# A change to a kernel

A Trainium2 kernel in raw Bass. Each change is traced through the code before it is run; then its result is given, and at the end why.

## The inputs

From the reference program:

~~~python
D_MODEL = 1024
BATCH = 1
SEQ = 256
DEPTH = 1
DEC_BATCH = 8
DEC_SEQ = 8
PAST_LEN = 2048
PAGE_SIZE = 128
SSD_D_INNER = D_MODEL
SSD_HEADDIM = 64
SSD_HEADS = SSD_D_INNER // SSD_HEADDIM
SSD_GROUPS = 2
SSD_STATE = 128
SSD_CONV = 4
SSD_CHUNK = 128
SSD_CONV_DIM = SSD_D_INNER + 2 * SSD_GROUPS * SSD_STATE
S5_WIDTH = D_MODEL
S5_GROUP = 16
S5_GROUPS = S5_WIDTH // S5_GROUP
S5_STATE = 64
IN_PROJ_SPLITS = (
    SSD_D_INNER,
    SSD_D_INNER + SSD_CONV_DIM,
    SSD_D_INNER + SSD_CONV_DIM + SSD_HEADS,
    SSD_D_INNER + SSD_CONV_DIM + SSD_HEADS + S5_WIDTH,
    SSD_D_INNER + SSD_CONV_DIM + SSD_HEADS + S5_WIDTH + D_MODEL,
)
IN_PROJ_DIM = SSD_D_INNER + SSD_CONV_DIM + SSD_HEADS + S5_WIDTH + 2 * D_MODEL
MEM_LEN = 256
MEM_HEADS = 4
MEM_HEAD_DIM = D_MODEL // MEM_HEADS
MOE_GROUPS = 4
MOE_EXPERTS_PER_GROUP = 8
MOE_TOP_K = 2
MOE_D_FF = D_MODEL // 2
NORM_EPS = 1e-6
kernel_name = 'hybrid_ssd_s5_memxattn_hmoe_step'
~~~

The reference program's inputs, by name, type and shape:

~~~text
x_prompt: float32 [1, 256, 1024]
x_sample: float32 [8, 8, 1024]
state_conv: float32 [1, 8, 3, 1536]
state_ssd: float32 [1, 8, 16, 64, 128]
state_s5_re: float32 [1, 8, 64, 64]
state_s5_im: float32 [1, 8, 64, 64]
cache_mem_k: float32 [1, 8, 256, 4, 256]
cache_mem_v: float32 [1, 8, 256, 4, 256]
mem_prompt: float32 [1, 256, 1024]
norm_mix_g: float32 [1, 1024]
w_in: float32 [1, 1024, 5648]
conv_w: float32 [1, 4, 1536]
conv_b: float32 [1, 1536]
ssd_dt_bias: float32 [1, 16]
ssd_a_log: float32 [1, 16]
ssd_d: float32 [1, 16]
ssd_norm_g: float32 [1, 1024]
w_ssd_branch: float32 [1, 1024, 1024]
s5_lambda_re: float32 [1, 64, 64]
s5_lambda_im: float32 [1, 64, 64]
s5_log_step: float32 [1, 64]
s5_b_re: float32 [1, 64, 64, 16]
s5_b_im: float32 [1, 64, 64, 16]
s5_c_re: float32 [1, 64, 16, 64]
s5_c_im: float32 [1, 64, 16, 64]
s5_d: float32 [1, 1024]
w_glu: float32 [1, 1024, 2048]
b_glu: float32 [1, 2048]
w_mix_out: float32 [1, 1024, 1024]
norm_mem_q_g: float32 [1, 1024]
norm_mem_kv_g: float32 [1, 1024]
w_mem_q: float32 [1, 1024, 1024]
w_mem_k: float32 [1, 1024, 1024]
w_mem_v: float32 [1, 1024, 1024]
w_mem_o: float32 [1, 1024, 1024]
norm_ffn_g: float32 [1, 1024]
w_router_group: float32 [1, 1024, 4]
b_router_group: float32 [1, 4]
w_router_expert: float32 [1, 1024, 32]
b_router_expert: float32 [1, 32]
w_exp_gate: float32 [1, 4, 8, 1024, 512]
w_exp_up: float32 [1, 4, 8, 1024, 512]
w_exp_down: float32 [1, 4, 8, 512, 1024]
norm_final_g: float32 [1024]
~~~

## The kernel

This version passes the check below. Parts that the changes do not touch are left out, as marked.

~~~python
from contextlib import ExitStack
import concourse.bass as bass
from concourse import mybir
F32 = mybir.dt.float32
F32R = mybir.dt.float32r
I32 = mybir.dt.int32
ACT = mybir.ActivationFunctionType
ALU = mybir.AluOpType
AX = mybir.AxisListType
P = 128
D = 1024
KT = D // P
NP, NS = 256, 64
T = NP + NS
NB, LS = 8, 8
ROWS = (128, 128, 64)
NC = 3
# ... lines 18 to 22 left out
NST = S5G * S5N // P
MEM, MH, MD = 256, 4, 256
# ... lines 25 to 29 left out
CH = 2048
RAW = 6
PAIR = 4
# ... lines 33 to 37 left out
RING = 6
STAT_SLOTS = 2
SPLIT_AT = 3 * 4096
Q = LS
NCK = T // Q
# ... lines 43 to 45 left out
V_MIX, V_SSD, V_Q, V_KV, V_FFN, V_D5, V_GLU, V_CW, V_CB = 0, 8, 16, 24, 32, 40, 48, 64, 112
BLOCKS = (
# ... lines 48 to 71 left out
    + [f"mv{m}" for m in range(4)]
)
LATE = {5: ["dtT"], 7: ["dt3"], 9: ["cs"]}
# ... lines 75 to 83 stand in the diff
    for m in range(CT):
        j += [f"xbc{m}"] + LATE.get(m, [])
    j += ["ye0", "yo0", "ye1", "yo1", "kk0", "kk1"]
    for ft in range(KT):
        j.append(f"fy{ft}")
# ... lines 89 to 109 left out
    j += [f"ga{m}" for m in range(4)] + ["ssy"]
    j += [f"ga{m}" for m in range(4, KT)] + [f"sb{m}" for m in range(KT)] + [f"gb{m}" for m in range(KT)]
    for h in range(2):
# ... lines 113 to 132 stand in the diff
    j += ["lg", "rk"]
    return j
PLAN = plan()
RB = 6
BANK = {job: (n % RB, n // RB) for n, job in enumerate(PLAN)}
assert len(BANK) == len(PLAN)
# ... lines 139 to 149 stand in the diff
def layer(nc, a, o):
    ctx = ExitStack()
    with ctx:
        def sb(name, shape, dt=F32):
            return ctx.enter_context(nc.sbuf_tensor(name, shape, dt))
        def sem(name):
            return ctx.enter_context(nc.semaphore(name))
        ring_at = (nc.sbuf_base + 31) // 32 * 32
        ring = sb("ring", [P, RING * 4096])
# ... lines 159 to 167 left out
        slots = [ring[:, 4096 * i:4096 * (i + 1)] for i in range(RING)]
        def w(at, *dims):
            n = 1
            for d in dims:
                n *= d
            v = work[:, at:at + n]
            return view(v, dims)
# ... lines 175 to 180 left out
        def view(v, dims):
            names = "abcd"[:len(dims)]
            if len(dims) == 1:
                return v
            kw = {names[i]: dims[i] for i in range(len(dims) - 1)}
            return v.rearrange(f"p ({' '.join(names)}) -> p {' '.join(names)}", **kw)
# ... lines 187 to 189 left out
        before = sb("before", [P, P])
# ... lines 191 to 211 left out
        ss = sb("ss", [P, 5])
# ... lines 213 to 220 left out
        psum = [ctx.enter_context(nc.psum_tensor(f"bank{i}", [P, 512], F32)) for i in range(8)]
# ... lines 222 to 226 left out
        def bank(job):
            return psum[BANK[job][0]]
        def got(eng, job):
            b, turn = BANK[job]
            eng.wait_ge(full[b], turn + 1)
        def done(eng, job):
            b, turn = BANK[job]
            eng.wait_ge(free[b], turn + 1)
        def emptied(ins, job):
            ins.then_inc(free[BANK[job][0]], 1)
# ... lines 237 to 241 left out
        def unit_of(name, half=0):
            return 2 * (BIDX[name] - SPLIT0) + half
        block = ctx.enter_context(nc.Block())
        xt = r(0, NC, D)
        hnT = w(0, KT, T)
        u5T = w(2560, Q, KT, NCK)
        kT = w(5120, KT, MEM)
        vm = w(7168, 2, D)
# ... lines 250 to 259 left out
        mnT = w(13056, KT, MEM)
# ... lines 261 to 266 left out
        memraw = view(ring[:, 21504:23552], (2, D))
# ... lines 268 to 275 left out
        bb = w(21760, 2, NST, S5K)
# ... lines 277 to 319 left out
        def op(at):
            return view(ops[at][:, :], (KT, T))
        hn_hi, hn_lo = op(18176), op(0)
        yb_hi, yb_lo = op(9216), op(13056)
        u5_hi, u5_lo = (view(ops[at][:, :], (Q, KT, NCK)) for at in (13056, 2560))
        mrg_hi, mrg_lo = op(0), op(15616)
        q_hi, q_lo = op(15360), op(0)
        ao_hi, ao_lo = op(0), op(15360)
# ... lines 328 to 340 stand in the diff
        pgT = w(3456, T)
        ysum = w(4608, D)
        tT = w(11008, KT, T)
        xhi, xlo = (view(xsplit[:, D * i:D * (i + 1)], (KT, P)) for i in range(2))
# ... lines 345 to 350 left out
        whi = [wsplit[:, 2 * CH * i:2 * CH * i + CH] for i in range(PAIR)]
        wlo = [wsplit[:, 2 * CH * i + CH:2 * CH * (i + 1)] for i in range(PAIR)]
# ... lines 353 to 361 left out
        def load_passes(eng):
            eng.wait_ge(s["npass"], 1)
            return eng.value_load(np_i[0:1, 0:1], min_val=1, max_val=NC)
        def squares(act, n0):
            for c in range(NC):
                R = ROWS[c]
                act.activation(hn2[0][0:R], h[0:R, c], ACT.Square, accum_out=ss[0:R, c:c + 1]).then_inc(s["ss"], 1)
                act.wait_ge(s["ss"], n0 + c + 1)
# ... lines 370 to 372 left out
        def _(sp):
            sp.dma_start(xt[:, 0:2, :], a["x_prompt"][0].rearrange("(c p) d -> p c d", p=P)).then_inc(s["ld_x"], 16)
            sp.dma_start(xt[0:NS, 2, :], a["x_sample"].rearrange("b l d -> (b l) d")).then_inc(s["ld_x"], 16)
            sp.dma_start(memraw, a["mem_prompt"][0].rearrange("(c p) d -> p c d", p=P)).then_inc(s["ld_mem"], 16)
            def load_block(n):
                name, weight, c0 = BLOCKS[n]
                m = n - STAT_SLOTS
                if m >= SPLIT0:
                    sp.wait_ge(s["wlo"], 2 * (m - SPLIT0) + 2)
                elif m >= 0:
                    got(sp, LAST[BLOCKS[m][0]])
                sp.dma_start(slots[n % STAT_SLOTS].rearrange("p (k n) -> p k n", k=KT), wblock(weight, c0)).then_inc(
# ... lines 385 to 390 stand in the diff
            load_block(1)
            for ri, name in enumerate(("state_s5_re", "state_s5_im")):
                small(st_nat[:, ri], a[name][0].rearrange("(r b) (s h) n -> (b s) r (h n)", r=2, h=2), "ld_s5")
            small(cv_nat[0:3 * NB], a["state_conv"][0].rearrange("b t n -> (b t) n"), "ld_s5")
            for ri, name in enumerate(("s5_c_re", "s5_c_im")):
                for h_ in range(2):
# ... lines 397 to 416 left out
            for t in range(KT):
# ... lines 418 to 422 left out
                if t >= 4:
                    sp.wait_ge(s[f"out_st{t % 4}"], 16 * (t // 4))
                sp.dma_start(hbuf[t % 4], a["state_ssd"][0].rearrange("b (t h) p n -> t (h p) b n", h=2)[t]).then_inc(
                    s[f"ld_st{t % 4}"], 16)
            for n in range(BIDX["ga1"], len(BLOCKS)):
                load_block(n)
                if BLOCKS[n][0] == "gb1":
# ... lines 430 to 448 stand in the diff
                sp.sem_inc(s[name], v)
            def load_chunk(g, skip, two, pos):
                x, part, half = CHUNKS[pos]
                slot, ex = pos % RAW, 2 * two + x
                if part < 2:
                    src = a[("w_exp_gate", "w_exp_up")[part]][0, skip:][bass.ds(g, 1), ex, 512 * half:512 * (half + 1)]
                else:
                    src = a["w_exp_down"][0, skip:][bass.ds(g, 1), ex, 256 * half:256 * (half + 1)]
                sp.dma_start(raw[slot].rearrange("p (k n) -> p k n", k=4 if part < 2 else 2),
                             src.rearrange("g (k p) f -> p (g k) f", p=P)).then_inc(raw_in[slot], 16)
# ... lines 459 to 467 left out
            npass = load_passes(sp)
# ... lines 469 to 473 left out
            sp.dma_start(gfin, a["norm_final_g"].rearrange("(a d) -> a d", a=1).to_broadcast([P, D])).then_inc(s["ld_fin"], 16)
        @block.gpsimd
        def _(pool):
            n = [0]
            def q(ins):
                n[0] += 1
                ins.then_inc(s["pool"], 1)
                pool.wait_ge(s["pool"], n[0])
# ... lines 482 to 553 left out
            pool.dma_start(o["ssdp"][0, 0].rearrange("(t h) p n -> (h p) t n", h=2), hlo).then_inc(s["out_hl"], 16)
# ... lines 555 to 564 left out
        def _(act):
            n = [0]
            def q(ins):
                n[0] += 1
                ins.then_inc(s["act"], 1)
                act.wait_ge(s["act"], n[0])
            def rows(dst, src, sem_):
                act.dma_start(dst, src).then_inc(s[sem_], 16)
# ... lines 573 to 582 left out
            def root(use, cols=slice(0, NC)):
                act.wait_ge(s["var"], use + 1)
                act.activation(rs0[:, cols], var[:, cols], ACT.Sqrt).then_inc(s["rs0"], 1)
            act.wait_ge(s["consts"], 1)
            act.wait_ge(s["ld_x"], 32)
            for c in range(NC):
                R = ROWS[c]
                act.activation(junk[0:R], xt[0:R, c], ACT.Square, accum_out=ss[0:R, c:c + 1]).then_inc(s["ss"], 1)
                act.wait_ge(s["ss"], c + 1)
            root(0)
            act.wait_ge(s["ld_mem"], 16)
# ... lines 594 to 600 stand in the diff
            act.activation(s5p[:, 3], s5p[:, 1], ACT.Exp).then_inc(s["s5c"], 1)
            act.activation(s5p[:, 0], s5p[:, 1], ACT.Exp, scale=float(Q))
# ... lines 603 to 608 stand in the diff
            got(act, "s5h")
            emptied(act.activation(h0s.rearrange("p r b s -> p (r b s)"), bank("s5h")[:, 0:512], ACT.Copy), "s5h")
# ... lines 611 to 648 left out
            def conv_in(m):
# ... lines 650 to 653 left out
                dst = cvin[m % 2]
# ... lines 655 to 657 left out
            def conv_silu(m):
# ... lines 659 to 661 left out
                src = v[:, 256:344].rearrange("p (b l) -> p b l", b=NB)[:, :, 3:11]
# ... lines 663 to 751 left out
            def split_unit(u):
                if u < UNITS:
                    n = SPLIT0 + u // 2
                    act.wait_ge(w_in_sem[n % STAT_SLOTS], loads(n))
                    if u >= 2:
                        got(act, UNIT_LAST[u - 2])
                    act.activation(uhi[u % 2], unit_raw(u), ACT.Copy).then_inc(s["whi"], 1)
# ... lines 759 to 779 left out
            for m in range(KT):
# ... lines 781 to 785 left out
                if m == 6:
                    for k in range(KT):
                        act.wait_ge(s["yn"], k + 1)
                        act.activation(yb_hi[:, k], y[:, k], ACT.Copy).then_inc(s["yb_hi"], 1)
# ... lines 790 to 793 left out
            for m in range(KT):
# ... lines 795 to 798 left out
                if m == 2:
                    done(act, "fy7")
                    act.activation(u5_hi, u5T, ACT.Copy).then_inc(s["u5_hi"], 1)
            def merged_hi(m):
                act.wait_ge(s["glu_used"], m + 1)
                act.activation(mrg_hi[:, m], mrg[:, m], ACT.Copy).then_inc(s["mrg_hi"], 1)
            for m in range(KT):
                if m % 4 == 0:
                    if m:
                        act.wait_ge(s["glu_used"], m)
                    for k in range(m, m + 4):
# ... lines 810 to 812 left out
                        emptied(act.activation(by_chunk(val[:, k - m]), bank(f"gv{k}")[:, 0:T].rearrange("p (j c) -> p j c", j=Q), ACT.Identity,
                                               bias=vec[:, V_GLU + k:V_GLU + k + 1]), f"gv{k}")
# ... lines 815 to 817 left out
                if m >= 2:
                    act.wait_ge(s["glu_used"], m - 1)
# ... lines 820 to 823 left out
            for i in range(4):
                split_unit(unit_of("mx0") + i + 1)
            done(act, f"mx3{NC - 1}")
            squares(act, 5)
            root(2)
            for c in range(NC):
                for hf in range(2):
# ... lines 831 to 846 stand in the diff
                    if b >= 2 and i == 0:
# ... lines 848 to 883 stand in the diff
            squares(act, 8)
            root(3)
            def chunk_hi(pos, turn):
                act.wait_ge(raw_in[pos % RAW], turn)
                act.activation(whi[pos % PAIR], raw[pos % RAW], ACT.Copy).then_inc(s["hi"], 1)
            for pos in range(AHEAD):
                chunk_hi(pos, 16)
            act.wait_ge(s["rt_a"], 1)
            act.activation(rt[:, 2, :, 0:NG], rt[:, 1, :, 0:NG], ACT.Exp).then_inc(s["rt_e"], 1)
            act.wait_ge(s["rt_a"], 2)
            act.activation(rt[:, 12, :, 0:1], rt[:, 11, :, 0:1], ACT.Exp).then_inc(s["rt_e"], 1)
            npass = load_passes(act)
            with act.Fori(0, npass) as rr:
# ... lines 897 to 902 left out
                def slots_in(grp, g, skip):
                    act.wait_ge(s["gx_full"], grp * 3 + 3)
                    act.activation(pgT, psum[5][:, 0:T], ACT.Copy)
                    act.activation(cg[:, NE * skip:][:, bass.ds(g * NE, NE)], psum[5][:, T:T + NE], ACT.Copy).then_inc(s["gx_free"], 1)
                def group(g, last):
                    grp = rr * NG + g
                    base = grp * GCH
                    for two in range(NE // 2):
                        b2 = base + two * NCH
                        def silu(x):
                            act.wait_ge(s["chunk_done"], b2 + (2, 6)[x] + CD0)
                            act.activation(sil[x], psum[x][:, :], ACT.Silu).then_inc(s["sil"], 1)
                        def ht(x):
                            act.wait_ge(s["t_full"], grp * NE + 2 * two + x + 1)
                            act.activation(hthi[x].rearrange("p j n -> p (j n)"), psum[4][:, :], ACT.Copy).then_inc(s["hthi"], 1)
# ... lines 918 to 944 left out
        def _(pe):
            at = [0]
            def take(job):
                assert PLAN[at[0]] == job, (PLAN[at[0]], job)
                at[0] += 1
                b, turn = BANK[job]
                if turn:
                    pe.wait_ge(free[b], turn)
                return psum[b]
            def end(ins, job):
                ins.then_inc(full[BANK[job][0]], 1)
            def tr(out, in_, rows=P):
                return nc.tensor.transpose(out, in_, ident[0:rows, 0:rows])
# ... lines 958 to 979 left out
            pe.wait_ge(s["ld_par"], 16 * 13)
# ... lines 981 to 985 left out
            def norm_in(i, kind, c):
                R = ROWS[c] if kind == "x" else P
                pe.wait_ge(s["xn"], i + 1)
                for hf in range(2):
                    b = take(f"{kind}{c}{hf}")
                    for j in range(4):
                        ins = tr(b[:, P * j:P * j + R], xn[i % 2][0:R, P * (4 * hf + j):P * (4 * hf + j + 1)], R)
                    end(ins, f"{kind}{c}{hf}")
            for c in range(NC):
                norm_in(c, "x", c)
# ... lines 996 to 1002 stand in the diff
            pe.wait_ge(s["ld_s5"], 16 * 7)
            b = take("s5h")
            for ri in range(2):
                for k in range(2):
                    ins = tr(b[:, 256 * ri + P * k:256 * ri + P * (k + 1)], st_nat[:, ri, k])
# ... lines 1008 to 1021 left out
            def chunk_in(i):
# ... lines 1023 to 1028 left out
                for st in range(4 * i, 4 * i + 4):
                    for ri in range(2):
                        for h_ in range(2):
                            c0 = NCK * (4 * ri + st % 4)
# ... lines 1033 to 1165 left out
            for c in range(NC):
                R, c0 = ROWS[c], P * c
# ... lines 1168 to 1203 left out
            for i in range(4):
# ... lines 1205 to 1207 left out
                for t in (2 * i, 2 * i + 1):
                    b = take(f"yi{t}")
                    pe.wait_ge(s["mt"], 3 * i + 3)
                    for c in range(NC):
                        R, mt = ROWS[c], dm[i % 2][c]
                        for q_ in range(2):
                            hd = 2 * t + q_
# ... lines 1215 to 1241 left out
            def proj_split(kind, m, hi_, lo_, ready=None):
                job, u = f"{kind}{m}", unit_of(f"{kind}{m // 4}", m % 4 // 2)
                b = take(job)
                pe.wait_ge(s["wlo"], u + 1)
                for k in range(KT):
                    if ready:
                        pe.wait_ge(s[ready], k + 1)
                    wh, wl = (v[u % 2][:, k, P * (m % 2):P * (m % 2 + 1)] for v in (uhi, ulo))
                    nc.tensor.matmul(b[:, 0:T], wh, hi_[:, k], start=(k == 0), stop=False)
                    nc.tensor.matmul(b[:, 0:T], wh, lo_[:, k], start=False, stop=False)
                    ins = nc.tensor.matmul(b[:, 0:T], wl, hi_[:, k], start=False, stop=(k == KT - 1))
                end(ins, job)
# ... lines 1254 to 1273 left out
            pe.wait_ge(s["yb_lo"], KT)
# ... lines 1275 to 1278 left out
            pe.wait_ge(s["u5_lo"], 1)
# ... lines 1280 to 1283 left out
            pe.wait_ge(s["mrg_lo"], KT)
# ... lines 1285 to 1287 left out
            def norm_tr(kind, use):
                for c in range(NC):
                    R = ROWS[c]
                    pe.wait_ge(s["hn2"], 3 * use + c + 1)
                    for hf in range(2):
                        b = take(f"{kind}{c}{hf}")
                        src = hn2[c % 2] if kind == "hq" else tn[:, c]
                        for j in range(4):
                            ins = tr(b[:, P * j:P * j + R], src[0:R, P * (4 * hf + j):P * (4 * hf + j + 1)], R)
                        end(ins, f"{kind}{c}{hf}")
                done(pe, f"{kind}20")
# ... lines 1299 to 1337 stand in the diff
                        for m in range(2):
# ... lines 1339 to 1349 stand in the diff
                        ins = nc.tensor.matmul(psum[6][32 * hd:32 * hd + LS, 0:MEM], qT[:, 2 * hd + k, cols],
                                               kbT[bb % 2][:, 2 * hd + k], start=(k == 0), stop=(k == 1))
                ins.then_inc(s["sb_full"], 1)
            def sample_out(bb):
                b = take(f"ot{bb}")
                pe.wait_ge(s["osb"], bb + 1)
# ... lines 1356 to 1391 stand in the diff
            for c in range(NC):
                R = ROWS[c]
                for k in range(KT):
# ... lines 1395 to 1398 left out
            pe.wait_ge(s["rt_oh"], 1)
# ... lines 1400 to 1412 left out
            npass = load_passes(pe)
# ... lines 1414 to 1506 left out
        def _(dve):
            n = [0]
            def q(ins):
                n[0] += 1
                ins.then_inc(s["dve"], 1)
                dve.wait_ge(s["dve"], n[0])
            TT, TS, STT = dve.tensor_tensor, dve.tensor_scalar, dve.scalar_tensor_tensor
            def root(use, cols=slice(0, NC)):
                TS(var[:, cols], ss[:, cols], 1.0 / D, EPS, ALU.mult, ALU.add).then_inc(s["var"], 1)
                dve.wait_ge(s["var"], use + 1)
                dve.wait_ge(s["rs0"], use + 1)
                q(dve.reciprocal(rs0[:, cols], rs0[:, cols]))
                q(TT(rs1[:, cols], rs0[:, cols], rs0[:, cols], ALU.mult))
                q(TT(rs1[:, cols], rs1[:, cols], var[:, cols], ALU.mult))
                q(TS(rs1[:, cols], rs1[:, cols], -0.5, 1.5, ALU.mult, ALU.add))
                q(TT(rs[:, cols], rs0[:, cols], rs1[:, cols], ALU.mult))
            dve.wait_ge(s["consts"], 1)
            dve.wait_ge(s["ld_par"], 16 * 13)
# ... lines 1525 to 1528 left out
            dve.tensor_copy(vec[:, :], bank("par")[:, 0:124])
            emptied(dve.tensor_copy(lam[:, :], bank("par")[:, 128:232]), "par")
            done(dve, "par")
# ... lines 1532 to 1545 stand in the diff
                    emptied(TT(dst[:, 4 * hf:4 * hf + 4, P * c:P * c + R],
# ... lines 1547 to 1557 stand in the diff
            q(TT(xi, li, step, ALU.mult))
            TT(xr, lr, step, ALU.mult).then_inc(s["s5w"], 1)
            magic = 12582912.0
            q(TS(k_, xi, 1.0 / TWO_PI, magic, ALU.mult, ALU.add))
            q(TS(k_, k_, magic, None, ALU.subtract))
# ... lines 1563 to 1568 left out
            TS(redc, redc, PI, -PI, ALU.min, ALU.max).then_inc(s["s5w"], 1)
# ... lines 1570 to 1587 left out
            q(TS(t0, lbr, 1.0, None, ALU.subtract))
# ... lines 1589 to 1591 left out
            q(TT(cr, t1, den, ALU.mult))
            q(TT(t1, lbi, lr, ALU.mult))
# ... lines 1594 to 1599 stand in the diff
            TT(bb[:, 0], bnat[:, 0], crb, ALU.mult)
            TT(bb[:, 1], bnat[:, 1], crb, ALU.mult)
            TT(tm, bnat[:, 1], cib, ALU.mult)
# ... lines 1603 to 1608 stand in the diff
            dve.tensor_copy(lpow[:, 0, Q - 1], lbr)
            q(dve.tensor_copy(lpow[:, 1, Q - 1], lbi))
# ... lines 1611 to 1740 left out
            for c in range(NC):
                R = ROWS[c]
                for i in range(2):
                    job = f"tr{c}{i}"
                    got(dve, job)
                    src = bank(job)[0:R, :].rearrange("p (n d) -> p n d", n=8)
# ... lines 1747 to 1806 left out
            def split_unit(u):
                if u < UNITS:
                    dve.wait_ge(s["whi"], u + 1)
                    TT(ulo[u % 2], unit_raw(u), uhi[u % 2].bitcast(F32), ALU.subtract).then_inc(s["wlo"], 1)
            def low(part, high, whole, v, count):
                dve.wait_ge(s[part + "_hi"], count)
                TT(v(high[1]), v(whole), v(high[0]).bitcast(F32), ALU.subtract).then_inc(s[part + "_lo"], 1)
# ... lines 1814 to 1855 left out
            for m in range(KT):
# ... lines 1857 to 1865 left out
                STT(out=mrg[:, m], in0=v, scalar=0.5, in1=mrg[:, m], op0=ALU.mult, op1=ALU.add).then_inc(s["glu_used"], 1)
# ... lines 1867 to 1869 left out
            dve.wait_ge(s["ld_h"], 32)
# ... lines 1871 to 1877 left out
            def norm(kind, use, gain, dst):
                dve.wait_ge(s["ss"], 5 + 3 * use)
                root(use + 1)
                def scale(c):
# ... lines 1882 to 1884 left out
                    TS((hn2[c % 2] if kind == "hq" else tn[:, c])[0:R], h[0:R, c], rs[0:R, c:c + 1], None, ALU.mult).then_inc(
# ... lines 1886 to 1888 left out
                for c in range(NC):
                    R = ROWS[c]
                    for hf in range(2):
                        job = f"{kind}{c}{hf}"
                        got(dve, job)
                        emptied(TT(dst[:, 4 * hf:4 * hf + 4, P * c:P * c + R],
                                   bank(job)[:, :].rearrange("p (k l) -> p k l", k=4)[:, :, 0:R],
                                   vec[:, gain + 4 * hf:gain + 4 * hf + 4].unsqueeze(2).to_broadcast([P, 4, R]), ALU.mult), job)
                    if c == 0:
                        scale(2)
            norm("hq", 1, V_Q, hn2T)
# ... lines 1900 to 1935 stand in the diff
                    got(dve, job)
                    if b >= 2 and i == 0:
# ... lines 1938 to 1966 stand in the diff
                for c in range(NC):
                    R, job = ROWS[c], f"o{i}{c}"
# ... lines 1969 to 1973 left out
            def chunk_lo(pos, n):
                dve.wait_ge(s["hi"], n)
                TT(wlo[pos % PAIR], raw[pos % RAW], whi[pos % PAIR].bitcast(F32), ALU.subtract).then_inc(s["lo"], 1)
# ... lines 1977 to 1995 left out
            first_max(lgG, NG, 0, 4).then_inc(s["rt_oh"], 1)
            dve.wait_ge(s["rt_oh"], 1)
            oh = rt[:, 4, :, 0:NG]
            TT(rt[:, 1, :, 0:NG], lgG, wide(top(0), NG), ALU.subtract).then_inc(s["rt_a"], 1)
# ... lines 2000 to 2005 left out
            TT(top(11), top(14), top(9), ALU.subtract).then_inc(s["rt_a"], 1)
            dve.wait_ge(s["rt_e"], 1)
# ... lines 2008 to 2029 left out
            npass = load_passes(dve)
# ... lines 2031 to 2133 left out
~~~

## The check

Each version is built for the chip and then run in the instruction-level simulator with its race detector on. The run must end, and the outputs must be finite and agree with the reference within bounds. A version can fail by a data race, a semaphore race, a deadlock, NaN or inf, wrong values, a read of memory that it has not written, or a refusal by the build. The simulator fills memory that was never written with NaN and refuses most reads of bytes that still belong to an earlier tile. The race detector takes semaphore waits and drains, with what follows from them, as order. Queue order serves between TensorE's matmuls and transposes, except in the row-tile case below; on another engine it does not order a compute instruction's write after an earlier compute instruction's read, whatever the distance. It also counts as data races, when nothing orders them, two engines on one PSUM bank and 32-partition quadrant, reads included; two matmuls from different row tiles of one tiling mode into one bank and quadrant; and two Pool instructions in which different Q7 cores both read or both write the same 16 partitions, the cores being counted from each operand's start partition. A wait on an engine's compute instruction covers its earlier compute instructions. Most reads of SBUF or PSUM bytes last written under another tensor's name are refused, padding included.

## Change 1, to the kernel above

~~~diff
--- before.py
+++ after.py
@@ -75,9 +75,9 @@
 def plan():
     j = ["par"]
     j += [f"x{c}{h}" for c in range(NC) for h in range(2)]
-    j += [f"u5{m}" for m in range(2)]
+    j += [f"u5{m}" for m in range(4)]
     j += [f"m{c}{h}" for c in range(2) for h in range(2)]
-    j += [f"u5{m}" for m in range(2, KT)]
+    j += [f"u5{m}" for m in range(4, KT)]
     j += ["s5h", "cvs"]
     j += [f"ct{q}" for q in range(4)]
     j += STAGE
@@ -113,20 +113,18 @@
         j += [f"gv{m}" for m in range(4 * h, 4 * h + 4)] + [f"gg{m}" for m in range(4 * h, 4 * h + 4)]
     j += [f"mx{u}{c}" for u in range(4) for c in range(NC)]
     j += [f"hq{c}{h}" for c in range(NC) for h in range(2)]
-    j += [f"q{m}" for m in range(KT)]
-    j += ["sc00", "sc01"]
-    for k in range(2 * MH):
-        j.append("pt%d%d" % divmod(k, MH))
-        if k + 2 < 2 * MH:
-            j.append("sc%d%d" % divmod(k + 2, MH))
-        j.append("ao%d%d" % divmod(k, MH))
-    j += [f"kt0{i}" for i in range(4)]
-    for b in range(NB):
-        if b < NB - 1:
-            j += [f"kt{b + 1}{i}" for i in range(4)]
-        if b:
-            j.append(f"ot{b - 1}")
-        j.append(f"sp{b}")
+    j += [f"q{m}" for m in range(4)] + [f"kt0{i}" for i in range(4)] + [f"q{m}" for m in range(4, KT)]
+    j.append("sc0")
+    for k in range(NB):
+        if k < NB - 1:
+            j.append(f"sc{k + 1}")
+        j.append(f"pt{k}")
+        if k:
+            j.append(f"ot{k - 1}")
+        j.append(f"sp{k}")
+        if k < NB - 1:
+            j += [f"kt{k + 1}{i}" for i in range(4)]
+        j.append(f"ao{k}")
     j.append(f"ot{NB - 1}")
     j += [f"o{u}{c}" for u in range(4) for c in range(NC)]
     j += [f"ft{c}{h}" for c in range(NC) for h in range(2)]
@@ -139,11 +137,11 @@
 LAST = {f"{kind}{i}": f"{kind}{4 * i + 3}" for kind, n in (("u5", 2), ("xbc", 3), ("mk", 2), ("z", 1)) for i in range(n)}
 LAST.update({f"mv{i}": f"mv{2 * i + 1}" for i in range(2)})
 SEMS = (
-    "ld_par ld_x ld_mem ld_small ld_s5 ld_b ld_st0 ld_st1 ld_st2 ld_st3 ld_k0 ld_k1 ld_v0 ld_v1 ld_h ld_fin "
+    "ld_par ld_x ld_mem ld_small ld_s5 ld_b ld_st0 ld_st1 ld_st2 ld_st3 ld_k0 ld_k1 ld_k2 ld_v0 ld_v1 ld_v2 ld_h ld_fin "
     "dve act pool consts rows ss var rs0 xn s5w s5c s5par bmat btab rtab rot hprev sls ctab kbd xc convout "
     "u5_out u5_in "
     "zs dtx sp_e dt_ready cs_in wdec etot bblk csd csm mt y_done ysq yr yn glu_used "
-    "whi wlo hn_hi hn_lo yb_hi yb_lo u5_hi u5_lo mrg_hi mrg_lo q_hi q_lo ao_hi ao_lo hn2 nmax pexp sb_full ob_full osb zeroed rt_a rt_e rt_oh npass "
+    "whi wlo hn_hi hn_lo yb_hi yb_lo u5_hi u5_lo mrg_hi mrg_lo q_hi q_lo ao_hi ao_lo hn2 nmax prn nmax_s pexp_s sb_full ob_full osb zeroed rt_a rt_e rt_oh npass "
     "y_half loads pg gx_full gx_free xhi chunk_done hi lo sil hh t_full hthi htlo y_free sc_full sc_free rgdec fin fy "
     "out_v out_k out_s5 out_cv out_st0 out_st1 out_st2 out_st3 out_hl out_y0 out_y1 out_y2"
 ).split()
@@ -328,13 +326,15 @@
         hn2 = [w(17920 + D * i, D) for i in range(2)]
         hn2T = w(0, KT, T)
         qT = w(2560, KT, T)
-        kv = [w(9216, 2, 2, D), view(slots[5], (2, 2, D))]
-        kbT = [w(13312, KT, MEM), w(5120, KT, MEM)]
+        kv = [view(slots[5], (2, 2, D)), view(ring[:, 8192:12288], (2, 2, D)), w(9216, 2, 2, D)]
+        kbT = [w(13312, KT, MEM), w(0, KT, MEM)]
         aoT = w(15360, KT, T)
-        pr = [w(18944, MEM), w(17920, MEM)]
-        pT = [w(19200, 2, P), w(18176, 2, P)]
-        oS = w(19456, MEM)
-        att = w(19712, 2, 4)
+        pr = [w(17920 + 256 * i, MEM) for i in range(2)]
+        pT = [w(18432 + 256 * i, 2, P) for i in range(2)]
+        spr = [w(18944 + 256 * i, MEM) for i in range(2)]
+        spT = [w(19456 + 256 * i, 2, P) for i in range(2)]
+        oS = w(19968, MEM)
+        att, satt = w(20224, 2, 4), w(20232, 2, 4)
         tn = w(0, NC, D)
         tT = w(11008, KT, T)
         pg = w(3072, NC, P)
@@ -385,6 +385,15 @@
                     w_in_sem[n % STAT_SLOTS], 16)
             def small(dst, src, sem_):
                 sp.dma_start(dst, src).then_inc(s[sem_], 16)
+            def load_memory(b):
+                for i, (name, short) in enumerate((("cache_mem_k", "k"), ("cache_mem_v", "v"))):
+                    if b >= 3:
+                        if i == 0:
+                            got(sp, f"kt{b - 3}3")
+                        else:
+                            sp.wait_ge(s["ob_full"], b - 2)
+                    sp.dma_start(kv[b % 3][:, i], a[name][0, b].rearrange("(c p) h d -> p c (h d)", p=P)).then_inc(
+                        s[f"ld_{short}{b % 3}"], 16)
             load_block(0)
             for ri, name in enumerate(("s5_b_re", "s5_b_im")):
                 small(bnat[:, ri], a[name][0].rearrange("(s h) n k -> (h n) s k", h=2), "ld_b")
@@ -430,19 +439,15 @@
                     sp.wait_ge(s["yn"], KT)
                     sp.dma_start(h[:, 0:2, :], a["x_prompt"][0].rearrange("(c p) d -> p c d", p=P)).then_inc(s["ld_h"], 16)
                     sp.dma_start(h[0:NS, 2, :], a["x_sample"].rearrange("b l d -> (b l) d")).then_inc(s["ld_h"], 16)
-            sp.wait_ge(s["glu_used"], KT)
-            sp.wait_ge(s["out_hl"], 16)
-            for i in range(4):
-                sp.wait_ge(s[f"out_st{i}"], 32)
-            for b in range(NB):
-                for i, (name, short) in enumerate((("cache_mem_k", "k"), ("cache_mem_v", "v"))):
-                    if b >= 2:
-                        if i == 0:
-                            got(sp, f"kt{b - 2}3")
-                        else:
-                            sp.wait_ge(s["ob_full"], b - 1)
-                    sp.dma_start(kv[b % 2][:, i], a[name][0, b].rearrange("(c p) h d -> p c (h d)", p=P)).then_inc(
-                        s[f"ld_{short}{b % 2}"], 16)
+                    sp.wait_ge(s["out_hl"], 16)
+                    load_memory(0)
+                    sp.wait_ge(s["y_done"], KT)
+                    load_memory(1)
+                if BLOCKS[n][0] == "q0":
+                    sp.wait_ge(s["glu_used"], KT)
+                    load_memory(2)
+            for b in range(3, NB):
+                load_memory(b)
             sp.wait_ge(s["ob_full"], NB)
             for name, v in (("chunk_done", CD0), ("lo", LO0), ("hh", 2), ("hthi", 1), ("htlo", 1), ("gx_free", 1),
                             ("sc_free", 1)):
@@ -594,7 +599,6 @@
             for c in range(2):
                 act.activation(junk, memraw[:, c], ACT.Square, accum_out=ss[:, 3 + c:4 + c]).then_inc(s["ss"], 1)
                 act.wait_ge(s["ss"], 4 + c)
-            root(1, slice(NC, NC + 2))
             act.wait_ge(s["s5w"], 1)
             act.activation(s5p[:, 0], lam[:, 2 * NST:3 * NST], ACT.Exp).then_inc(s["s5c"], 1)
             act.wait_ge(s["s5w"], 2)
@@ -603,6 +607,7 @@
             act.wait_ge(s["s5w"], 3)
             act.activation(e[:, 0, 1], s5p[:, 6], ACT.Sin)
             act.activation(e[:, 0, 0], s5p[:, 7], ACT.Sin).then_inc(s["s5c"], 1)
+            root(1, slice(NC, NC + 2))
             for m in range(KT):
                 got(act, f"u5{m}")
                 emptied(act.activation(u5T[:, :, m], by_chunk(bank(f"u5{m}")[:, 0:T]), ACT.Copy), f"u5{m}")
@@ -831,16 +836,6 @@
                     done(act, f"hq{c}{hf}")
                     v = (slice(None), slice(4 * hf, 4 * hf + 4), slice(P * c, P * c + ROWS[c]))
                     act.activation(q_hi[v], hn2T[v], ACT.Copy).then_inc(s["q_hi"], 1)
-            for m in range(KT):
-                if m % 2 == 0:
-                    split_unit(unit_of("q0") + m // 2 + 1)
-                got(act, f"q{m}")
-                emptied(act.activation(qT[:, m], bank(f"q{m}")[:, 0:T], ACT.Copy, scale=1.0 / 16), f"q{m}")
-            split_unit(unit_of("o0", 1))
-            def exps(k, scores):
-                act.wait_ge(s["nmax"], k + 1)
-                act.activation(pr[k % 2], scores[:, 0:MEM], ACT.Exp, bias=att[:, k % 2, 0:1],
-                               accum_out=att[:, k % 2, 1:2]).then_inc(s["pexp"], 1)
             def keys(b):
                 for i in range(2):
                     got(act, f"kt{b}{2 * i}")
@@ -848,36 +843,47 @@
                         act.wait_ge(s["sb_full"], b - 1)
                     emptied(act.activation(kbT[b % 2][:, 4 * i:4 * i + 2].rearrange("p k m -> p (k m)"),
                                            bank(f"kt{b}{2 * i}")[:, :], ACT.Copy), f"kt{b}{2 * i}")
-            exps(0, bank("sc00"))
-            for k in range(2 * MH):
-                c, hd = divmod(k, MH)
-                if k < 7:
-                    if k:
-                        got(act, "pt%d%d" % divmod(k - 1, MH))
-                    exps(k + 1, bank("sc%d%d" % divmod(k + 1, MH)))
-                got(act, f"pt{c}{hd}")
+            for m in range(KT):
+                if m % 2 == 0:
+                    split_unit(unit_of("q0") + m // 2 + 1)
+                if m == 4:
+                    keys(0)
+                got(act, f"q{m}")
+                emptied(act.activation(qT[:, m], bank(f"q{m}")[:, 0:T], ACT.Copy, scale=1.0 / 16), f"q{m}")
+            split_unit(unit_of("o0", 1))
+            def exps(k):
+                act.wait_ge(s["nmax"], k + 1)
+                emptied(act.activation(pr[k % 2], bank(f"sc{k}")[:, 0:MEM], ACT.Exp, bias=att[:, k % 2, 0:1],
+                                       accum_out=att[:, k % 2, 1:2]), f"sc{k}")
+            def sample_exps(b):
+                act.wait_ge(s["nmax_s"], b + 1)
+                act.activation(spr[b % 2], psum[6][:, 0:MEM], ACT.Exp, bias=satt[:, b % 2, 0:1],
+                               accum_out=satt[:, b % 2, 1:2]).then_inc(s["pexp_s"], 1)
+            def attended(c0, c1):
+                act.activation(ao_hi[:, :, c0:c1], aoT[:, :, c0:c1], ACT.Copy).then_inc(s["ao_hi"], 1)
+            exps(0)
+            sample_exps(0)
+            for k in range(NB):
+                got(act, f"pt{k}")
                 if k >= 2:
-                    got(act, "ao%d%d" % divmod(k - 2, MH))
-                emptied(act.activation(pT[k % 2].rearrange("p m l -> p (m l)"), bank(f"pt{c}{hd}")[:, 0:256], ACT.Copy),
-                        f"pt{c}{hd}")
-            keys(0)
-            exps(8, psum[6])
-            for b in range(NB):
-                if b < NB - 1:
-                    keys(b + 1)
-                got(act, f"sp{b}")
-                if b >= 2:
-                    act.wait_ge(s["ob_full"], b - 1)
+                    got(act, f"ao{k - 2}")
+                emptied(act.activation(pT[k % 2].rearrange("p m l -> p (m l)"), bank(f"pt{k}")[:, 0:256], ACT.Copy), f"pt{k}")
+                got(act, f"sp{k}")
+                if k >= 2:
+                    act.wait_ge(s["ob_full"], k - 1)
+                emptied(act.activation(spT[k % 2].rearrange("p m l -> p (m l)"), bank(f"sp{k}")[:, 0:256], ACT.Copy), f"sp{k}")
+                if k < NB - 1:
+                    exps(k + 1)
+                    keys(k + 1)
+                    sample_exps(k + 1)
                 else:
-                    got(act, f"ao1{2 + b}")
-                emptied(act.activation(pT[b % 2].rearrange("p m l -> p (m l)"), bank(f"sp{b}")[:, 0:256], ACT.Copy), f"sp{b}")
-                if b < NB - 1:
-                    exps(8 + b + 1, psum[6])
-                if b == 1:
-                    done(act, "ao13")
-                    act.activation(ao_hi[:, :, 0:NP], aoT[:, :, 0:NP], ACT.Copy).then_inc(s["ao_hi"], 1)
+                    act.wait_ge(s["sb_full"], NB)
+                    done(act, "ao3")
+                    attended(0, P)
+                    done(act, f"ao{NB - 1}")
+                    attended(P, NP)
             done(act, f"ot{NB - 1}")
-            act.activation(ao_hi[:, :, NP:T], aoT[:, :, NP:T], ACT.Copy).then_inc(s["ao_hi"], 1)
+            attended(NP, T)
             for i in range(1, 4):
                 split_unit(unit_of("o0") + i + 1)
             done(act, f"o3{NC - 1}")
@@ -996,7 +1002,7 @@
             done(pe, "x21")
             done(pe, "x20")
             for m in range(KT):
-                if m == 2:
+                if m == 4:
                     for c in range(2):
                         norm_in(NC + c, "m", c)
                 proj("u5", m, hnT, T)
@@ -1299,39 +1305,9 @@
                 done(pe, f"{kind}21")
             norm_tr("hq", 0)
             pe.wait_ge(s["q_lo"], 2 * NC)
-            for m in range(KT):
-                proj_split("q", m, q_hi, q_lo)
-            done(pe, "q7")
-            def scores(k):
-                c, hd = divmod(k, MH)
-                b = take(f"sc{c}{hd}")
-                for i in range(2):
-                    ins = nc.tensor.matmul(b[:, 0:MEM], qT[:, 2 * hd + i, P * c:P * (c + 1)], kT[:, 2 * hd + i],
-                                           start=(i == 0), stop=(i == 1))
-                end(ins, f"sc{c}{hd}")
-            scores(0)
-            scores(1)
-            for k in range(2 * MH):
-                c, hd = divmod(k, MH)
-                b = take(f"pt{c}{hd}")
-                done(pe, f"sc{c}{hd}")
-                for i in range(2):
-                    ins = tr(b[:, P * i:P * (i + 1)], pr[k % 2][:, P * i:P * (i + 1)])
-                end(ins, f"pt{c}{hd}")
-                if k + 2 < 2 * MH:
-                    scores(k + 2)
-                b = take(f"ao{c}{hd}")
-                done(pe, f"pt{c}{hd}")
-                for dt_i in range(2):
-                    for i in range(2):
-                        ins = nc.tensor.matmul(b[:, P * dt_i:P * (dt_i + 1)],
-                                               vm[:, i, MD * hd + P * dt_i:MD * hd + P * (dt_i + 1)], pT[k % 2][:, i],
-                                               start=(i == 0), stop=(i == 1))
-                end(ins, f"ao{c}{hd}")
-            pe.wait_ge(s["zeroed"], 1)
             def keys(bb):
-                K = kv[bb % 2][:, 0]
-                pe.wait_ge(s[f"ld_k{bb % 2}"], 16 * (bb // 2 + 1))
+                K = kv[bb % 3][:, 0]
+                pe.wait_ge(s[f"ld_k{bb % 3}"], 16 * (bb // 3 + 1))
                 for i in range(4):
                     b = take(f"kt{bb}{i}")
                     for k in range(2):
@@ -1339,11 +1315,23 @@
                             ft = 2 * i + k
                             ins = tr(b[:, 256 * k + P * m:256 * k + P * (m + 1)], K[:, m, P * ft:P * (ft + 1)])
                     end(ins, f"kt{bb}{i}")
+            for m in range(KT):
+                if m == 4:
+                    keys(0)
+                proj_split("q", m, q_hi, q_lo)
+            done(pe, "q7")
+            def scores(k):
+                c, hd = divmod(k, MH)
+                b = take(f"sc{k}")
+                for i in range(2):
+                    ins = nc.tensor.matmul(b[:, 0:MEM], qT[:, 2 * hd + i, P * c:P * (c + 1)], kT[:, 2 * hd + i],
+                                           start=(i == 0), stop=(i == 1))
+                end(ins, f"sc{k}")
             def sample_scores(bb):
                 for i in range(4):
                     done(pe, f"kt{bb}{i}")
                 if bb:
-                    pe.wait_ge(s["pexp"], 8 + bb)
+                    pe.wait_ge(s["pexp_s"], bb)
                 cols = slice(NP + LS * bb, NP + LS * (bb + 1))
                 for hd in range(MH):
                     for k in range(2):
@@ -1356,36 +1344,51 @@
                 for k in range(2):
                     ins = tr(b[:, P * k:P * (k + 1)], oS[:, P * k:P * (k + 1)])
                 end(ins, f"ot{bb}")
-            keys(0)
+            scores(0)
+            pe.wait_ge(s["zeroed"], 1)
             sample_scores(0)
-            for bb in range(NB):
-                V = kv[bb % 2][:, 1]
-                if bb < NB - 1:
-                    keys(bb + 1)
-                if bb:
-                    sample_out(bb - 1)
-                b = take(f"sp{bb}")
-                pe.wait_ge(s["pexp"], 8 + bb + 1)
-                for k in range(2):
-                    ins = tr(b[:, P * k:P * (k + 1)], pr[bb % 2][:, P * k:P * (k + 1)])
-                end(ins, f"sp{bb}")
-                if bb < NB - 1:
-                    sample_scores(bb + 1)
-                done(pe, f"sp{bb}")
-                pe.wait_ge(s[f"ld_v{bb % 2}"], 16 * (bb // 2 + 1))
-                if bb:
-                    pe.wait_ge(s["osb"], bb)
-                for hd in range(MH):
-                    for k in range(2):
-                        ins = nc.tensor.matmul(psum[7][32 * hd:32 * hd + LS, 0:MD], pT[bb % 2][:, k, 32 * hd:32 * hd + LS],
-                                               V[:, k, MD * hd:MD * (hd + 1)], start=(k == 0), stop=(k == 1))
+            for k in range(NB):
+                hd, V = k % MH, kv[k % 3][:, 1]
+                if k < NB - 1:
+                    scores(k + 1)
+                b = take(f"pt{k}")
+                pe.wait_ge(s["prn"], k + 1)
+                for i in range(2):
+                    ins = tr(b[:, P * i:P * (i + 1)], pr[k % 2][:, P * i:P * (i + 1)])
+                end(ins, f"pt{k}")
+                if k:
+                    sample_out(k - 1)
+                b = take(f"sp{k}")
+                pe.wait_ge(s["pexp_s"], k + 1)
+                for i in range(2):
+                    ins = tr(b[:, P * i:P * (i + 1)], spr[k % 2][:, P * i:P * (i + 1)])
+                end(ins, f"sp{k}")
+                if k < NB - 1:
+                    keys(k + 1)
+                b = take(f"ao{k}")
+                done(pe, f"pt{k}")
+                for dt_i in range(2):
+                    for i in range(2):
+                        ins = nc.tensor.matmul(b[:, P * dt_i:P * (dt_i + 1)],
+                                               vm[:, i, MD * hd + P * dt_i:MD * hd + P * (dt_i + 1)], pT[k % 2][:, i],
+                                               start=(i == 0), stop=(i == 1))
+                end(ins, f"ao{k}")
+                done(pe, f"sp{k}")
+                pe.wait_ge(s[f"ld_v{k % 3}"], 16 * (k // 3 + 1))
+                if k:
+                    pe.wait_ge(s["osb"], k)
+                for h_ in range(MH):
+                    for i in range(2):
+                        ins = nc.tensor.matmul(psum[7][32 * h_:32 * h_ + LS, 0:MD], spT[k % 2][:, i, 32 * h_:32 * h_ + LS],
+                                               V[:, i, MD * h_:MD * (h_ + 1)], start=(i == 0), stop=(i == 1))
                 ins.then_inc(s["ob_full"], 1)
+                if k < NB - 1:
+                    sample_scores(k + 1)
             sample_out(NB - 1)
-            done(pe, "ot7")
-            done(pe, "ao13")
-            pe.wait_ge(s["ao_lo"], 2)
             for i in range(4):
                 for c in range(NC):
+                    if i == 0:
+                        pe.wait_ge(s["ao_lo"], c + 1)
                     tok_split("o", i, c, ao_hi, ao_lo)
             norm_tr("ft", 1)
             b = take("lg")
@@ -1532,14 +1535,9 @@
             TS(hglu[:, :], vec[:, V_GLU + KT:V_GLU + 2 * KT], 0.5, None, ALU.mult).then_inc(s["s5w"], 1)
             dve.wait_ge(s["ss"], NC)
             root(0)
-            def norm_in(i, kind, c):
-                R = ROWS[c] if kind == "x" else P
-                src = xt[0:R, c] if kind == "x" else memraw[:, c]
-                if i >= 2:
-                    j = i - 2
-                    got(dve, f"x{j}1")
+            def scaled(i, src, R):
                 TS(xn[i % 2][0:R], src, rs[0:R, i:i + 1], None, ALU.mult).then_inc(s["xn"], 1)
-                dst, v0 = (hnT, V_MIX) if kind == "x" else (mnT, V_KV)
+            def turned(kind, c, R, dst, v0):
                 for hf in range(2):
                     job = f"{kind}{c}{hf}"
                     got(dve, job)
@@ -1547,11 +1545,11 @@
                                bank(job)[:, :].rearrange("p (k l) -> p k l", k=4)[:, :, 0:R],
                                vec[:, v0 + 4 * hf:v0 + 4 * hf + 4].unsqueeze(2).to_broadcast([P, 4, R]), ALU.mult), job)
             for c in range(NC):
-                norm_in(c, "x", c)
-            dve.wait_ge(s["ss"], NC + 2)
-            root(1, slice(NC, NC + 2))
-            for c in range(2):
-                norm_in(NC + c, "m", c)
+                R = ROWS[c]
+                if c == 2:
+                    got(dve, "x01")
+                scaled(c, xt[0:R, c], R)
+                turned("x", c, R, hnT, V_MIX)
             (step, xr, xi, mag, k_, t0, red, redc, lbr, lbi, cr, ci, den, t1, t2, t3) = (s5p[:, i] for i in range(16))
             lr, li = lam[:, 0:NST], lam[:, NST:2 * NST]
             dve.wait_ge(s["s5c"], 1)
@@ -1594,6 +1592,11 @@
             q(TT(t2, t0, li, ALU.mult))
             q(TT(t1, t1, t2, ALU.subtract))
             q(TT(ci, t1, den, ALU.mult))
+            dve.wait_ge(s["ss"], NC + 2)
+            root(1, slice(NC, NC + 2))
+            for c in range(2):
+                got(dve, f"x{c + 1}1")
+                scaled(NC + c, memraw[:, c], P)
             dve.wait_ge(s["ld_b"], 32)
             crb, cib = (v.unsqueeze(2).to_broadcast([P, NST, S5K]) for v in (cr, ci))
             tm, tm2 = w(15104, NST, S5K), w(15616, NST, S5K)
@@ -1603,6 +1606,8 @@
             q(TT(tm2, bnat[:, 0], cib, ALU.mult))
             TT(bb[:, 0], bb[:, 0], tm, ALU.subtract)
             q(TT(bb[:, 1], bb[:, 1], tm2, ALU.add))
+            for c in range(2):
+                turned("m", c, P, mnT, V_KV)
             ptmp = w(15104, 2, 4, NST)
             dve.memset(lpow[:, 0, Q], 1.0)
             dve.memset(lpow[:, 1, Q], 0.0)
@@ -1900,36 +1905,8 @@
             for c in range(NC):
                 for hf in range(2):
                     low("q", (q_hi, q_lo), hn2T, lambda x: x[:, 4 * hf:4 * hf + 4, P * c:P * c + ROWS[c]], 2 * c + hf + 1)
-            for i in range(4):
-                split_unit(unit_of("q0") + i + 1)
-            split_unit(unit_of("o0", 1))
-            def minus_max(k, src):
-                q(dve.reduce_max(att[:, k % 2, 3:4], src[:, 0:MEM], AX.X))
-                TS(att[:, k % 2, 0:1], att[:, k % 2, 3:4], -1.0, None, ALU.mult).then_inc(s["nmax"], 1)
-            def inverse(k):
-                dve.wait_ge(s["pexp"], k + 1)
-                q(dve.reciprocal(att[:, k % 2, 2:3], att[:, k % 2, 1:2]))
-                return att[:, k % 2, 2:3]
-            def head_out(k):
-                c, hd = divmod(k, MH)
-                got(dve, f"ao{c}{hd}")
-                emptied(dve.tensor_copy(aoT[:, 2 * hd:2 * hd + 2, P * c:P * (c + 1)],
-                                        bank(f"ao{c}{hd}")[:, 0:256].rearrange("p (k l) -> p k l", k=2)), f"ao{c}{hd}")
             dve.memset(psum[6][:, :], 0.0)
             dve.memset(psum[7][:, :], 0.0).then_inc(s["zeroed"], 1)
-            got(dve, "sc00")
-            minus_max(0, bank("sc00"))
-            for k in range(2 * MH):
-                c, hd = divmod(k, MH)
-                if k < 7:
-                    job = "sc%d%d" % divmod(k + 1, MH)
-                    got(dve, job)
-                    minus_max(k + 1, bank(job))
-                inv = inverse(k)
-                emptied(TS(pr[k % 2], pr[k % 2], inv, None, ALU.mult), f"sc{c}{hd}")
-                if k:
-                    head_out(k - 1)
-            head_out(7)
             def keys(b):
                 for i in range(2):
                     job = f"kt{b}{2 * i + 1}"
@@ -1938,29 +1915,57 @@
                         dve.wait_ge(s["sb_full"], b - 1)
                     emptied(dve.tensor_copy(kbT[b % 2][:, 4 * i + 2:4 * i + 4].rearrange("p k m -> p (k m)"),
                                             bank(job)[:, :]), job)
+            for i in range(4):
+                split_unit(unit_of("q0") + i + 1)
+                if i == 1:
+                    keys(0)
+            split_unit(unit_of("o0", 1))
+            def minus_max(v, src, name):
+                q(dve.reduce_max(v[:, 3:4], src[:, 0:MEM], AX.X))
+                TS(v[:, 0:1], v[:, 3:4], -1.0, None, ALU.mult).then_inc(s[name], 1)
+            def normalized(k):
+                v = att[:, k % 2]
+                done(dve, f"sc{k}")
+                q(dve.reciprocal(v[:, 2:3], v[:, 1:2]))
+                TS(pr[k % 2], pr[k % 2], v[:, 2:3], None, ALU.mult).then_inc(s["prn"], 1)
+            def head_out(k):
+                c, hd = divmod(k, MH)
+                got(dve, f"ao{k}")
+                emptied(dve.tensor_copy(aoT[:, 2 * hd:2 * hd + 2, P * c:P * (c + 1)],
+                                        bank(f"ao{k}")[:, 0:256].rearrange("p (k l) -> p k l", k=2)), f"ao{k}")
             def sample_out(b):
                 got(dve, f"ot{b}")
                 emptied(dve.tensor_copy(
                     aoT[:, :, NP + LS * b:NP + LS * (b + 1)].rearrange("p (h k) l -> p k h l", k=2),
                     bank(f"ot{b}")[:, 0:256].rearrange("p (k h l) -> p k h l", k=2, h=MH)[:, :, :, 0:LS]), f"ot{b}")
-            keys(0)
-            dve.wait_ge(s["sb_full"], 1)
-            minus_max(8, psum[6])
-            for b in range(NB):
-                if b < NB - 1:
-                    keys(b + 1)
-                if b:
-                    sample_out(b - 1)
-                inv = inverse(8 + b)
-                if b < NB - 1:
-                    dve.wait_ge(s["sb_full"], b + 2)
-                    minus_max(8 + b + 1, psum[6])
-                dve.wait_ge(s["ob_full"], b + 1)
-                TS(oS, psum[7][:, 0:MD], inv, None, ALU.mult).then_inc(s["osb"], 1)
-                if b == 2:
-                    low("ao", (ao_hi, ao_lo), aoT, lambda x: x[:, :, 0:NP], 1)
+            def sample_max(b):
+                dve.wait_ge(s["sb_full"], b + 1)
+                minus_max(satt[:, b % 2], psum[6], "nmax_s")
+            got(dve, "sc0")
+            minus_max(att[:, 0], bank("sc0"), "nmax")
+            sample_max(0)
+            for k in range(NB):
+                normalized(k)
+                if k < NB - 1:
+                    got(dve, f"sc{k + 1}")
+                    minus_max(att[:, (k + 1) % 2], bank(f"sc{k + 1}"), "nmax")
+                if k:
+                    sample_out(k - 1)
+                if k < NB - 1:
+                    keys(k + 1)
+                head_out(k)
+                v = satt[:, k % 2]
+                dve.wait_ge(s["pexp_s"], k + 1)
+                q(dve.reciprocal(v[:, 2:3], v[:, 1:2]))
+                dve.wait_ge(s["ob_full"], k + 1)
+                TS(oS, psum[7][:, 0:MD], v[:, 2:3], None, ALU.mult).then_inc(s["osb"], 1)
+                if k < NB - 1:
+                    sample_max(k + 1)
+                else:
+                    low("ao", (ao_hi, ao_lo), aoT, lambda x: x[:, :, 0:P], 1)
+                    low("ao", (ao_hi, ao_lo), aoT, lambda x: x[:, :, P:NP], 2)
             sample_out(NB - 1)
-            low("ao", (ao_hi, ao_lo), aoT, lambda x: x[:, :, NP:T], 2)
+            low("ao", (ao_hi, ao_lo), aoT, lambda x: x[:, :, NP:T], 3)
             for i in range(4):
                 if i:
                     split_unit(unit_of("o0") + i + 1)
~~~

### Trace

1. Hunks in order.
- Plan: four `u5` jobs precede `m`. Attention becomes one eight-trip loop of `sc,pt,ot,sp,kt,ao`, with `kt0*` between `q3` and `q4`.
- SEMS: `ld_k2`, `ld_v2`, `prn`, `nmax_s`, `pexp_s` arrive; `pexp` goes.
- Buffers: `kv` has three places (ring 20480..24576, ring 8192..12288, work 9216..13312). `kbT[1]` is work 0..2048. `spr`, `spT`, `satt` are new, and scratch ends at 20240.
- SP: `load_memory` is added and the `out_st` waits go.
- ACT: `root(1)` moves after the `Sin`; the attention loop is merged and `attended` comes in three parts.
- PE: `m` norms move to `m == 4`; the loop is merged.
- DVE: memory norm is split into `scaled` and `turned`; the loop is merged; `low("ao")` runs three times.

2. Does the early norm deadlock? Positions: `par` 0, `x` 1..6, `u50..u53` 7..10, `m` 11..14. `m00` takes bank 5 after `x20`, `m01` bank 0 after `x21`, `m10` bank 1 after `u50`, `m11` bank 2 after `u51`. ACT copies `u50` only after `root(1)`, which needs `var` 2. DVE raises that after `ci`, having needed `s5c` and `ss` increments that ACT issues before `root(1)`. No cycle.

3. Is `xn` overwritten early? `scaled(3)` waits for `x11`, `scaled(4)` for `x21`, so each alternate buffer's previous transpose is finished. For the x rows, `c == 2` waits for `x01`. `tm` and `tm2` cover work 15104..16128, clear of `mnT` at 13056..15104. The addresses of `xn` and of anything but `kv[0]` reusing `memraw` are in omitted lines and stay open.

4. q phase. ACT at `m == 4` splits unit q0+3, which needs `q3`, and then does `keys(0)`. PE does `keys(0)` before `q4`, waiting for `ld_k0` at 16, which SP issues back at `gb1`. `kt02` and `kt03` follow `q0` and `q1` in their banks; `q6` and `q7` follow `kt00` and `kt01`. DVE has split q0+2 before its `keys(0)`, so `q4` has its weights. SP's `glu_used` KT wait after `q0` precedes `q1`'s load and depends only on the glu stage. No circle.

5. Merged loop banks, with 9 jobs per trip and six banks. In a middle trip: sc@1, pt@2, ot@3, sp@4, kt@5..8, ao@9. Each take needs the job six earlier: sc ← sp(k-1); pt, ot, sp ← kt0, kt1, kt2 of the preceding trip; kt0 ← its kt3; kt1 ← ao(k-1); kt2 ← sc(k+1); kt3 ← pt(k); ao ← ot(k-1). The sensitive one is kt2: ACT empties `sc{k+1}` in `exps(k+1)` after `sp{k}`, and DVE gives `nmax` before its `keys(k+1)`. `sp{k}` precedes the keys on PE. ot(k-1) is emptied by DVE before `head_out(k)`. Trip 0 lacks ot, and the final trip lacks sc and kt, which only shortens the chain. PE's call order equals the plan.

6. Cross-trip waits. PE's `sp{k}` needs `pexp_s` k+1, whose `sample_exps(k)` ends the preceding ACT trip; its `nmax_s` comes from DVE's `sample_max(k)` after `ob_full` k. PE raises `ob_full` k and then `sb_full` k+1 in that order. At k=0, `sample_scores(0)` waits for `zeroed` and all `kt0*`. At k=7 there is no further score. The loop advances.

7. Can scratch be overwritten while read?
- `exps(k+1)` writes `pr` after `got pt{k}`, which covers PE's read for k-1.
- `spr` is guarded likewise by `sp{k}`, `pT` by `ao{k-2}`, `spT` by `ob_full` k-1, and `oS` by `ot{k-1}`.
- `att` column 0 is rewritten after `done sc{k-1}`; `satt` column 0 after `pexp_s` k.
- ACT's new accumulator outputs follow DVE's earlier reciprocals through `nmax` and `nmax_s`.
- DVE's own rewrites have `q` waits between; the automatic DRAIN after each DVE op alone would not serve, as the Trainium skill's VectorE page warns for read-after-write.

8. PSUM. The Trainium skill's PSUM page counts two engines on one bank and quadrant as a collision even when both read. DVE reduces `sc` before `nmax`, and ACT reads after it. On bank 6, `sb_full`, `nmax_s`, `pexp_s` pass ownership PE to DVE to ACT to PE. On bank 7, `ob_full` and `osb` do so between PE and DVE. `kt` halves are separate jobs in separate banks.

9. Address overlaps. `kbT[1]` covers `q_lo`, yet ACT and DVE write it only after `kt1*` filled, and PE issued those after `q7`. TensorE matmuls complete in program order. `kbT[0]` ends at 15360, where `q_hi` starts. `head_out` writes `aoT` over `q_hi` after all q products. `ao_hi` at 0 covers `kbT[1]`; ACT waits for `sb_full` 8 first. `ao_lo` shares `aoT`'s bytes column for column, and each `low` waits for the matching `ao_hi` 1, 2, 3. ACT's `done ao3`, `done ao7` and `done ot7` cover DVE's writes. PE waits for `ao_lo` c+1 before each token block.

10. Cache loads. `load_memory(3)` refills K after `kt03` and V after `ob_full` 1; for b=7 these are `kt43` and `ob_full` 5. PE waits for 16·(b//3+1), giving 16, 32, 48 across b=0, 3, 6. The next increment follows PE's preceding wait, so the counts stay ordered. Every engine and operand kind was already in use; no GpSimd touches PSUM.

11. The removed `out_st0..3` at 32 waits ordered state output reads before cache loads. Now `kv[0]` follows `yn` and `out_hl`, `kv[1]` follows `y_done`, and `kv[2]` follows `glu_used`. The places of `hbuf`, and any other wait on those output DMAs at 32, are in omitted lines. If `hbuf` shares bytes with a `kv` buffer and no other wait covers those reads, this is a data race; printed lines establish neither condition.

12. Weighing: the printed handoffs, bank turns and overlaps all close. The riskiest visible new access is `kbT[1]` over `q_lo`, then `ao_hi` over `kbT[1]`; it is closed by PE order with `got kt1*` and by `act.wait_ge(s["sb_full"], NB)`. The residual risk is a data race from the dropped `out_st` waits or the longer lives of `memraw` and `xn`. A pass is forecast, with that reservation.

Verdict before the run: it passes the check (chance of passing: 65 in 100).

### Result

The version passed the check. It also gave the right result on a Trainium2 chip.

## Why change 1 passed

A near version deadlocked:

~~~text
DeadlockException: Deadlock detected!
simulate(): machine quiescent with 29 timeline(s) still parked — deadlock:
  core 0 I-2596: parked on SemWait { wait: SyncWait { sync_type: semaphore, id: 126, ant_name: Some("xn"), wait_mode: sem_ge_imm, wait_value: Some(4), wait_reg: None }, receive_overhead_ns: 12 }
  core 0 I-849: parked on SemWait { wait: SyncWait { sync_type: semaphore, id: 129, ant_name: Some("s5par"), wait_mode: sem_ge_imm, wait_value: Some(1), wait_reg: None }, receive_overhead_ns: 8 }
  core 0 I-8619: parked on SemWait { wait: SyncWait { sync_type: semaphore, id: 128, ant_name: Some("s5c"), wait_mode: sem_ge_imm, wait_value: Some(1), wait_reg: None }, receive_overhead_ns: 7 }
[cut]
~~~

From that version to this one:

~~~diff
--- before.py
+++ after.py
@@ -600,5 +600,4 @@
                 act.activation(junk, memraw[:, c], ACT.Square, accum_out=ss[:, 3 + c:4 + c]).then_inc(s["ss"], 1)
                 act.wait_ge(s["ss"], 4 + c)
-            root(1, slice(NC, NC + 2))
             act.wait_ge(s["s5w"], 1)
             act.activation(s5p[:, 0], lam[:, 2 * NST:3 * NST], ACT.Exp).then_inc(s["s5c"], 1)
@@ -609,4 +608,5 @@
             act.activation(e[:, 0, 1], s5p[:, 6], ACT.Sin)
             act.activation(e[:, 0, 0], s5p[:, 7], ACT.Sin).then_inc(s["s5c"], 1)
+            root(1, slice(NC, NC + 2))
             for m in range(KT):
                 got(act, f"u5{m}")
~~~

The easiest place to break was the moved memory norm. DVE now runs `root(1, slice(NC, NC + 2))` after `ci`, so `var` reaches 2 only after DVE has passed `dve.wait_ge(s["s5c"], 1)`. ACT raises `s5c` three times, the last on the second `Sin`. This version calls ACT's `root(1, ...)` only after that, so its `act.wait_ge(s["var"], use + 1)` can be met.

In the near version ACT's `root(1, ...)` stood before the first `Exp`. ACT then waits for `var` 2, DVE for `s5c` 1, and neither increment can be issued. The message fits: one timeline is parked on `s5c` at 1, and another on `xn` at 4. The latter is likely PE's `norm_in(3, "m", 0)`, whose fourth scaled tile DVE writes after the same `root(1)`. ACT's wait on `var` is not among the printed lines (the list is cut), so that link comes from the code.

The kernel before the change also had ACT's `root(1)` early. It was safe there because DVE ran its own `root(1)` before waiting on `s5c`.

The deciding rule comes from the code: each engine's waits block its later increments, so two engines must meet their mutual waits in compatible order. The pass on the chip is reported only for this version; the near version on a chip is not run.

The trace in hindsight. Step 2 decided it: it followed ACT's `root(1)` to `var` 2 and DVE's path to `s5c`, the same cycle that parked the near version. The bank turns of steps 2, 4 and 5 recount correctly, as do the cache counts 16, 32, 48 of step 10. Step 2's claim about what DVE needed before `ci` and step 4's "which needs `q3`" lean partly on left-out lines. Steps 3 and 11 left open the reuse of `xn` and `memraw` and the dropped `out_st` waits. The race detector reported nothing there, which settles them for the simulator, though the layout of `hbuf` remains unprinted.

To carry over. When one engine's half of a two-engine handshake moves past other waits, list both engines' waits and increments in order and check that the partner's half has moved past the increments the first engine now needs.
